# A change to a kernel

A Trainium2 kernel in raw Bass. Each change is traced through the code before it is run; then its result is given, and at the end why.

## The inputs

From the reference program:

~~~python
D_MODEL = 1024
BATCH = 1
SEQ = 512
DEPTH = 2
DEC_BATCH = 8
DEC_SEQ = 8
PAST_LEN = 4096
PAGE_SIZE = 128
N_A_LAYERS = (DEPTH + 1) // 2
N_C_LAYERS = DEPTH // 2
POOL_WINDOWS = (2, 4, 8, 16)
POOL_GROUPS = len(POOL_WINDOWS)
POOL_WIDTH = D_MODEL // 2
POOL_GW = POOL_WIDTH // POOL_GROUPS
POOL_BUF = max(POOL_WINDOWS) - 1
MLSTM_HEADS = 4
MLSTM_WIDTH = D_MODEL // 2
MLSTM_HD = MLSTM_WIDTH // MLSTM_HEADS
MLSTM_CHUNK = 64
CONV_W = 4
MIX_A = POOL_WIDTH + MLSTM_WIDTH
IN_A = 2 * POOL_WIDTH + 5 * MLSTM_WIDTH + 2 * MLSTM_HEADS
NSA_HEADS = 16
NSA_HD = D_MODEL // NSA_HEADS
NSA_KV = 4
NSA_REP = NSA_HEADS // NSA_KV
NSA_WIDTH = NSA_HEADS * NSA_HD
KVW = NSA_KV * NSA_HD
IN_C = NSA_WIDTH + 6 * KVW + 3 * NSA_HEADS + NSA_WIDTH
CMP_STRIDE = 16
CMP_BLOCK = 2 * CMP_STRIDE
SEL_BLOCK = 64
SEL_TOP = 16
WINDOW = 512
ROPE_THETA = 500000.0
ROPE_DIM = NSA_HD // 4
Q_BLOCK = 16
NEG = -1e30
FORCE = 1e4
EPS = 1e-6
kernel_name = "hybrid_pool_mlstm_nsa_decode_step"
~~~

The reference program's inputs, by name, type and shape:

~~~text
x_prompt: float32 [1, 512, 1024]
x_sample: float32 [8, 8, 1024]
c_prompt: float32 [1, 1024]
c_sample: float32 [8, 1024]
state_pool: float32 [1, 8, 15, 512]
state_conv: float32 [1, 8, 3, 1024]
state_C: float32 [1, 8, 4, 128, 128]
state_n: float32 [1, 8, 4, 128]
state_m: float32 [1, 8, 4]
cache_cmp_k: float32 [1, 320, 128, 4, 64]
cache_cmp_v: float32 [1, 320, 128, 4, 64]
cache_sel_k: float32 [1, 320, 128, 4, 64]
cache_sel_v: float32 [1, 320, 128, 4, 64]
cache_win_k: float32 [1, 8, 512, 4, 64]
cache_win_v: float32 [1, 8, 512, 4, 64]
page_table: int32 [8, 32]
a_norm: float32 [1, 1024]
a_ada_w: float32 [1, 1024, 3072]
a_ada_b: float32 [1, 3072]
a_w_in: float32 [1, 1024, 3592]
a_b_if: float32 [1, 8]
a_pool_w: float32 [1, 4, 128, 128]
a_pool_scale: float32 [1, 512]
a_conv_w: float32 [1, 4, 1024]
a_conv_b: float32 [1, 1024]
a_head_norm: float32 [1, 512]
a_w_out: float32 [1, 1024, 1024]
c_norm: float32 [1, 1024]
c_ada_w: float32 [1, 1024, 3072]
c_ada_b: float32 [1, 3072]
c_w_in: float32 [1, 1024, 3632]
c_b_gate: float32 [1, 48]
c_cmp_k_pos: float32 [1, 32]
c_cmp_k_w1: float32 [1, 64, 64]
c_cmp_k_b1: float32 [1, 64]
c_cmp_k_w2: float32 [1, 64, 64]
c_cmp_v_pos: float32 [1, 32]
c_cmp_v_w1: float32 [1, 64, 64]
c_cmp_v_b1: float32 [1, 64]
c_cmp_v_w2: float32 [1, 64, 64]
c_w_out: float32 [1, 1024, 1024]
final_norm: float32 [1024]
~~~

## The kernel

This version passes the check below. Parts that the changes do not touch are left out, as marked.

~~~python
from contextlib import ExitStack
import numpy as np
import concourse.bass as bass
from concourse import mybir
F32 = mybir.dt.float32
I32 = mybir.dt.int32
ALU = mybir.AluOpType
ACT = mybir.ActivationFunctionType
AX = mybir.AxisListType
P = 128
D = 1024
KT = D // P
TP = 512
NB = 8
TS = 8
NS = NB * TS
NT = TP + NS
# ... lines 18 to 20 left out
HD = 128
# ... lines 22 to 26 left out
PAST = PAGES * P
# ... lines 28 to 36 left out
PS = 15 + TS
CL = 3 + TP
CS = 3 + TS
# ... lines 40 to 42 left out
def const_array():
    parts, at = [], 0
# ... lines 45 to 54 left out
    put("block_keep", ((s[:, None] // TS == s[None, :] // TS) & (s[:, None] <= s[None, :])).astype(float))
    put("batch_rows", (s[:, None] // TS == np.arange(NB)[None, :]).astype(float))
# ... lines 57 to 59 left out
    seg[TP::TS] = 0
# ... lines 61 to 64 left out
    half = DH // 8
# ... lines 66 to 74 left out
    tok = np.concatenate([np.arange(TP), PAST + np.tile(np.arange(TS), NB)])
# ... lines 76 to 88 left out
    put("row_token", np.stack([(s[:, None] == b * TS + rows_t[None, :]) for b in range(NB)], 1).reshape(NS, -1).astype(float))
# ... lines 90 to 96 left out
    new = np.stack([np.where((s[None, :] // TS == b) & (s[None, :] % TS <= rows_t[:, None]), 0.0, NEG)
# ... lines 98 to 124 left out
    parts, at = [], 0
# ... lines 126 to 164 left out
def weight_chunks(v):
# ... lines 166 to 172 left out
    kc, vc, ks, vs, kw, vw = (kv_columns(c, 1024 + 256 * n) for n in range(6))
    cols += [kc, vc, ks, kw, vs, vw, head_pairs(c[:, 0:1024]), head_pairs(c[:, 1024 + 1536 + 48:])]
# ... lines 175 to 188 left out
        self.at = {n: i + 1 for i, n in enumerate(self.names)}
# ... lines 190 to 199 left out
def build(nc, v):
    with ExitStack() as ctx:
        def sbuf(name, cols, dt=F32, parts=P):
            return ctx.enter_context(nc.sbuf_tensor(name, [parts, cols], dt))
        def sem(name):
            return ctx.enter_context(nc.semaphore(name))
# ... lines 206 to 213 left out
        ps = ctx.enter_context(nc.psum_tensor("ps", [P, 8, 512], F32))
        ident, ones, eps = fixed[:, 0:P], fixed[:, P:2 * P], fixed[:, 2 * P:2 * P + 1]
# ... lines 216 to 219 left out
        modC = mods[:, 216:432].rearrange("p (k b) -> p k b", b=9)
# ... lines 221 to 247 left out
        proj_done, proj_evac = sem("proj_done"), sem("proj_evac")
        ada_main, ada_parts = sem("ada_main"), sem("ada_parts")
        w_extra = sem("w_extra")
        w_ready = [sem(f"w_ready{i}") for i in range(RING)]
# ... lines 252 to 262 left out
        def project(pe, name, plan, moving, narrow, between=None, ready=None, each_step=None, halves_apart=None):
            seen = set()
            parts_at = [None]
            def add_parts():
# ... lines 267 to 271 left out
                for ct in range(4):
                    last = pe.matmul(out[:, 9 * ct:9 * ct + 9], adap[:, ct * P:ct * P + P], ada_sum, start=True, stop=True)
                last.then_inc(proj_done, 1)
            parts = 0
            for i, (chunk, kind, index) in enumerate(plan):
# ... lines 277 to 302 left out
                if kind == "F":
                    ct = index % 4
# ... lines 305 to 308 left out
                    for k, half, out in steps:
                        if each_step is not None:
                            each_step(i, k, half)
                        last = pe.matmul(out[:, 0:HT], w[:, k, ct * P:ct * P + P], moving[k][:, half * HT:half * HT + HT],
# ... lines 313 to 342 left out
        in_small, in_x, in_n, in_consts = sem("in_small"), sem("in_x"), sem("in_n"), sem("in_consts")
        in_first = sem("in_first")
# ... lines 345 to 374 left out
        class Norm:
            def __init__(self, name, mod, norm, h, sq, std, am):
                self.mod, self.norm, self.h, self.sq, self.std, self.am = mod, norm, h, sq, std, am
                self.squared, self.added = sem(name + "_squared"), sem(name + "_added")
                self.summed, self.rooted = sem(name + "_summed"), sem(name + "_rooted")
                self.scaled, self.h_prompt, self.h_sample = sem(name + "_scaled"), sem(name + "_hp"), sem(name + "_hs")
# ... lines 381 to 398 left out
        def norm_dve(dve, n, mod_evac=0):
# ... lines 400 to 411 left out
            for k in range(0, KT, 2):
                dve.tensor_tensor(n.h[:, k:k + 2], xT[:, k:k + 2], n.std.unsqueeze(1).to_broadcast([P, 2, NT]), ALU.mult).then_inc(n.scaled, 1)
            if mod_evac:
                dve.wait_ge(proj_evac, mod_evac)
            dve.scalar_tensor_tensor(out=n.am, in0=n.mod[:, 8:16, :], scalar=1.0,
                                     in1=n.norm.unsqueeze(2).to_broadcast([P, KT, 9]), op0=ALU.add, op1=ALU.mult).then_inc(n.scaled, 1)
            dve.drain()
            hs = n.h[:, :, TP:NT].rearrange("p k (b t) -> p k b t", b=NB)
            dve.tensor_tensor(hs, hs, n.am[:, :, 1:9].unsqueeze(3).to_broadcast([P, KT, NB, TS]), ALU.mult)
            dve.drain()
            dve.tensor_tensor(hs, hs, n.mod[:, 0:8, 1:9].unsqueeze(3).to_broadcast([P, KT, NB, TS]),
                              ALU.add).then_inc(n.h_sample, 1)
        nA = Norm("normA", modA, sm("a_norm"), hT, qk_, std, amod)
        csil_zero, csilu_done = sem("csil_zero"), sem("csilu_done")
        pads_done, conv_done, conv_free = sem("pads_done"), sem("conv_done"), sem("conv_free")
        pool_mm, gate_done = sem("pool_mm"), sem("gate_done")
        pool_in, pool_out, out_staged, outs = sem("pool_in"), sem("pool_out"), sem("out_staged"), sem("outs")
# ... lines 429 to 432 left out
        with nc.Block() as block:
# ... lines 434 to 486 left out
            def _(act):
# ... lines 488 to 499 left out
                def evac_ada(i, index, mod, bias):
# ... lines 501 to 504 left out
                    act.activation(adap, main, ACT.Copy).then_inc(ada_parts, 1)
                    act.wait_ge(proj_done, u0 + i + 1)
                    for ct in range(4):
                        k = 4 * index + ct
                        last = act.activation(mod[:, k, :], samp[:, 9 * ct:9 * ct + 9], ACT.Identity, bias=bias[:, k:k + 1])
# ... lines 510 to 517 left out
                for i, (chunk, kind, index) in enumerate(plan_a):
                    if i < 4:
                        continue
                    if kind == "A":
                        ours = chunk in W_ADA_A
                        evac_ada(i, index, modA if ours else modC, sm("a_ada_b" if ours else "c_ada_b"))
# ... lines 524 to 528 left out
                    if chunk in (W_QK, W_QK + 1):
                        act.activation(qkE[:, index, 3:3 + HT], main[:, 0:HT], ACT.Copy)
                        act.activation(qkE[:, index, 3 + HT:CL], samp[:, 0:TP - HT], ACT.Copy)
                        last = act.activation(qkE[:, index, CL:].rearrange("p (b j) -> p b j", b=NB)[:, :, 3:CS], s8, ACT.Copy)
                    elif chunk == W_POOL:
                        act.activation(xpE[:, index, 15:15 + HT], main[:, 0:HT], ACT.Copy)
                        act.activation(xpE[:, index, 15 + HT:PL], samp[:, 0:TP - HT], ACT.Copy)
                        last = act.activation(xpE[:, index, PL:].rearrange("p (b j) -> p b j", b=NB)[:, :, 15:PS], s8, ACT.Copy)
# ... lines 537 to 539 left out
                    elif chunk == W_V:
                        m = P if index < 4 else NS
                        last = act.activation(va[0:m, index, :, 0:HD], main[0:m, :].rearrange("p (h e) -> p h e", h=H), ACT.Copy)
# ... lines 543 to 557 left out
            def _(dve):
# ... lines 559 to 569 left out
                def conv(i):
# ... lines 571 to 575 left out
                    xs = qkE[:, i, CL:].rearrange("p (b j) -> p b j", b=NB)
# ... lines 577 to 579 left out
                    dve.tensor_scalar(ys, xs[:, :, 0:TS], cw[:, i, 0:1], cb[:, i:i + 1], ALU.mult, ALU.add)
                    for j in range(1, 4):
# ... lines 582 to 584 left out
                        last = dve.scalar_tensor_tensor(out=ys, in0=xs[:, :, j:j + TS], scalar=cw[:, i, j:j + 1],
# ... lines 586 to 632 left out
                dve.tensor_copy(cstage[:, :, 1:9, :], qkE[:, :, CL:].rearrange("p k (b j) -> p k b j", b=NB)[:, :, :, TS:CS]).then_inc(out_staged, 1)
                dve.tensor_copy(pstage[:, :, 0, :], xpE[:, :, TP:PL])
                dve.tensor_copy(pstage[:, :, 1:9, :], xpE[:, :, PL:].rearrange("p k (b j) -> p k b j", b=NB)[:, :, :, TS:PS]).then_inc(out_staged, 1)
# ... lines 636 to 660 left out
        KS = HD ** -0.5
        in_c, zeroed = sem("in_c"), sem("zeroed")
        win_out = sem("win_out")
        pe_m, act_m, dve_m = sem("pe_mlstm"), sem("act_mlstm"), sem("dve_mlstm")
        hs4 = range(H)
        PE = Order(["stats"] + [("kt", h) for h in hs4] + [n for h in hs4 for n in
                   [("bc", h)] + [("s", h, i) for i in range(5)] + [("pv", h, i) for i in range(5)] + [("cp", h)]
                   + [("cs", h, i) for i in range(3)]] + [("ht", h) for h in hs4])
# ... lines 669 to 679 left out
        with nc.Block() as block:
# ... lines 681 to 701 left out
            def _(pe):
                pe.wait_ge(act_m, AC["rows"])
                pe.wait_ge(dve_m, DV["rows"])
                for t in range(4):
                    pe.transpose(ps[:, 0, t * P:t * P + P], stat_in[:, t * P:t * P + P], ident)
                pe.transpose(ps[0:NS, 1, 0:P], stat_in[:, TP:NT], ident).then_inc(pe_m, PE.one("stats"))
                for h in hs4:
                    if h:
                        pe.wait_ge(dve_m, DV[("wgk", h - 1)])
                    for t in range(4):
                        pe.transpose(ps[:, 6, t * P:t * P + P], qk[:, 4 + h, t * P:t * P + P], ident)
                    pe.transpose(ps[0:NS, 7, 0:P], qk[:, 4 + h, TP:NT], ident).then_inc(pe_m, PE.one(("kt", h)))
                for h in hs4:
# ... lines 715 to 718 left out
                    pe.matmul(ps[:, 1, P:P + NB], head_rows[:, h, :], wi[:, TS - 1:NS:TS], start=True, stop=True)\
# ... lines 720 to 760 left out
                for h in hs4:
                    for t in range(4):
                        pe.transpose(ps[:, 2 * h, t * P:t * P + P], hm[:, t, h, :], ident)
                    pe.transpose(ps[:, 2 * h + 1, 0:NS], hm[0:NS, 4, h, :], ident[0:NS, 0:NS]).then_inc(pe_m, PE.one(("ht", h)))
            @block.scalar
            def _(act):
# ... lines 767 to 774 left out
                for h in hs4:
# ... lines 776 to 780 left out
                    for tt in range(5):
                        m = P if tt < 4 else NS
                        act.wait_ge(pe_m, PE[("pv", h, tt)])
                        act.activation(hm[0:m, tt, h, :], ps[0:m, 4 + tt % 2, 0:HD], ACT.Copy)
                        act.activation(den[0:m, tt * H + h:tt * H + h + 1], ps[0:m, 4 + tt % 2, HD:HD + 1], ACT.Copy)\
                            .then_inc(act_m, AC.one(("hm", h, tt)))
                    act.wait_ge(pe_m, PE[("cp", h)])
                    act.activation(cst[:, h, :], ps[:, 6, 0:129], ACT.Copy).then_inc(act_m, AC.one(("cp", h)))
# ... lines 789 to 791 left out
            def _(dve):
# ... lines 793 to 808 left out
                dve.tensor_tensor(t0[:, TP:NT:TS], t0[:, TP:NT:TS], m0, ALU.max)
# ... lines 810 to 814 left out
                m_last = Mrow[:, TP + TS - 1:NT:TS].unsqueeze(2).to_broadcast([H, NB, TS])
                dve.tensor_scalar(stat_in[64:64 + H, 0:TP], r[:, 0:TP], Mrow[:, TP - 1:TP], None, ALU.subtract)
                dve.tensor_tensor(stat_in[64:64 + H, TP:NT].rearrange(by_b, b=NB), r[:, TP:NT].rearrange(by_b, b=NB), m_last, ALU.subtract)
                dve.tensor_tensor(wi.rearrange(by_b, b=NB), m0.unsqueeze(2).to_broadcast([H, NB, TS]),
# ... lines 819 to 821 left out
                dve.tensor_copy(mst[:, 1:9], t1[:, TP + TS - 1:NT:TS]).then_inc(dve_m, DV.one("rows"))
# ... lines 823 to 826 left out
                for h in hs4:
                    dve.wait_ge(pe_m, PE[("kt", h)])
                    for t in range(4):
                        dve.tensor_scalar(wgk[:, t, h, :], ps[:, 6, t * P:t * P + P], stats[:, t, 64 + h:65 + h], KS, ALU.mult, ALU.mult)
                    dve.tensor_scalar(wgk[0:NS, 4, h, :], ps[0:NS, 7, 0:P], stats[0:NS, 4, 64 + h:65 + h], KS, ALU.mult, ALU.mult)\
# ... lines 832 to 840 left out
                def weights(h, st):
# ... lines 842 to 850 left out
                    dve.scalar_tensor_tensor(out=PTm[0:m, pt_at[st]:pt_at[st] + n], in0=ps[0:m, 2 + st % 2, 0:n], scalar=KS,
                                             in1=e[:, 0:n], op0=ALU.mult, op1=ALU.mult).then_inc(dve_m, DV.one(("p", h, st)))
                for h in hs4:
# ... lines 854 to 860 left out
                    dq = bass.AP(qz.tensor, qz.offset, [qz.ap[0], [NS + TS, NB], [1, TS]])
# ... lines 862 to 866 left out
                    dve.tensor_tensor(wgkz[0:NS], wgk[0:NS, 4, h, :].unsqueeze(1).to_broadcast([NS, NB, HD]),
                                      ca("batch_rows", NS).unsqueeze(2).to_broadcast([NS, NB, HD]), ALU.mult)\
# ... lines 869 to 890 left out
                dve.tensor_tensor(hm3, hm3, den.unsqueeze(2).to_broadcast([P, 5 * H, HD]), ALU.mult)
# ... lines 892 to 899 left out
                dve.tensor_tensor(hm3, hm3, ssq.unsqueeze(2).to_broadcast([P, 5 * H, HD]), ALU.mult).then_inc(dve_m, DV.one("hm"))
# ... lines 901 to 907 left out
        def residual(dve, name, mod, count, after=None):
            for i in range(count):
# ... lines 910 to 916 left out
                dve.tensor_tensor(s8, s8, mod[:, 16 + i, 1:9].unsqueeze(2).to_broadcast([P, NB, TS]), ALU.mult)
# ... lines 918 to 926 left out
        zT = take(KT * NT).rearrange("p (k n) -> p k n", k=KT)
# ... lines 928 to 978 left out
        nC = Norm("normC", modC, sm("c_norm"), hC, None, stdC, amC)
# ... lines 980 to 1011 left out
        in_d, swapped, roped, set_up = sem("in_d"), sem("swapped"), sem("roped"), sem("set_up")
        gate_sum, gate_sig, qblk_done = sem("gate_sum"), sem("gate_sig"), sem("qblk_done")
# ... lines 1014 to 1016 left out
        with nc.Block() as block:
# ... lines 1018 to 1058 left out
            def _(act):
# ... lines 1060 to 1066 left out
                for i, (chunk, kind, index) in enumerate(plan_c):
# ... lines 1068 to 1070 left out
                    if chunk in (W_CC, W_VV):
                        out = vv[:, index, :] if chunk == W_VV else (ccz[:, index, :] if index < 4 else cczs)
                        last = act.activation(out[0:m, :], main[0:m, :], ACT.Copy)
                    elif chunk is None:
                        last = act.activation(gates[0:m, index, :], main[0:m, 0:48], ACT.Copy)
                    else:
                        z = chunk in (W_ZC, W_ZC + 1)
                        out = kk[:, index, :] if chunk == W_KK else (zT if z else qT)[:, index, :]
                        f = ACT.Silu if z else ACT.Copy
# ... lines 1080 to 1085 left out
            def _(dve):
                dve.scalar_tensor_tensor(out=nC.am, in0=nC.mod[:, 8:16, :], scalar=1.0,
                                         in1=nC.norm.unsqueeze(2).to_broadcast([P, KT, 9]), op0=ALU.add, op1=ALU.mult)
                dve.wait_ge(nC.rooted, 3)
                for lo, hi in ((0, P), (P, 2 * P), (TP, NT), (2 * P, 3 * P), (3 * P, TP)):
                    dve.reciprocal(stdC[:, lo:hi], stdC[:, lo:hi])
                    dve.drain()
                    last = dve.tensor_tensor(nC.h[:, :, lo:hi], xT[:, :, lo:hi], stdC[:, lo:hi].unsqueeze(1).to_broadcast([P, KT, hi - lo]),
# ... lines 1094 to 1099 left out
                    dve.tensor_tensor(hs, hs, nC.am[:, :, 1:9].unsqueeze(3).to_broadcast([P, KT, NB, TS]), ALU.mult)
                    dve.drain()
                    dve.tensor_tensor(hs, hs, nC.mod[:, 0:8, 1:9].unsqueeze(3).to_broadcast([P, KT, NB, TS]),
# ... lines 1103 to 1105 left out
                for x, name in enumerate("kv"):
# ... lines 1107 to 1112 left out
                    for g in range(2):
                        rows = slice(g * DH, g * DH + DH)
                        dve.tensor_copy(w1b[rows, x, rows], sm("w1" + name)[rows, :])
                        dve.tensor_copy(w2b[rows, x, rows], sm("w2" + name)[rows, :])
                for g in range(2):
                    rows, o = slice(g * DH, g * DH + DH), g * DH
# ... lines 1119 to 1134 left out
                for gp in range(2):
                    for g2 in range(2):
                        for r in range(R):
                            row = (2 * gp + g2) * 32 + r
                            rows = slice(g2 * DH, g2 * DH + DH)
                            dve.tensor_copy(qblk[rows, gp, :, row:row + 4 * TS - 3:4],
                                            qT[rows, gp * 4 + r, TP:NT].rearrange("p (b t) -> p b t", b=NB))
                dve.wait_ge(proj_evac, u0c + len(plan_c))
                dve.tensor_tensor(gates, gates, sm("b_gate").unsqueeze(1).to_broadcast([P, 5, 48]), ALU.add).then_inc(gate_sum, 1)
# ... lines 1144 to 1162 left out
        def compress_dve_keys(dve, kcT, n, bank, bank2):
            cos = cd("cmp_cos")[:, 0:n].unsqueeze(1).to_broadcast([P, 2, n])
            sin = cd("cmp_sin")[:, 0:n].unsqueeze(1).to_broadcast([P, 2, n])
# ... lines 1166 to 1171 left out
        pe_p, act_p, dve_p = sem("pe_pcmp"), sem("act_pcmp"), sem("dve_pcmp")
# ... lines 1173 to 1175 left out
        with nc.Block() as block:
            @block.tensor
            def _(pe):
# ... lines 1179 to 1192 left out
                for gp in range(2):
                    for g2 in range(2):
                        rows = slice(g2 * DH, g2 * DH + DH)
# ... lines 1196 to 1199 left out
            def _(act):
# ... lines 1201 to 1205 left out
                act.activation(vcP, ps[0:2 * NC_P, 5, 0:P], ACT.Copy).then_inc(act_p, AC2.one("vcs"))
            @block.vector
            def _(dve):
# ... lines 1209 to 1220 left out
                dve.tensor_tensor(g3, ps[:, 2, 0:NB * 48].rearrange("p (b c) -> p b c", b=NB),
                                  cc_("row_head").unsqueeze(1).to_broadcast([P, NB, 48]), ALU.mult)
# ... lines 1223 to 1235 left out
        negm, sums, rs = (take_ring(8).rearrange("p (s h) -> p s h", s=4) for _ in range(3))
# ... lines 1237 to 1252 left out
        in_pm = sem("in_prompt_masks")
        pe_a, act_a, dve_a = sem("pe_attn"), sem("act_attn"), sem("dve_attn")
# ... lines 1255 to 1287 left out
        CR = 4
        SLOT = GP * 512
        pe_c, act_c, dve_c = sem("pe_cmp"), sem("act_cmp"), sem("dve_cmp")
        cring_slots = [spare[:, 0:SLOT], spare[:, SLOT:2 * SLOT], ccz_, constC[:, 0:SLOT]]
        cring = [slot.rearrange("p (q c) -> p q c", q=GP) for slot in cring_slots]
        c_in = [[sem(f"c_in_{eng}{s}") for s in range(CR)] for eng in ("sp", "pool")]
# ... lines 1294 to 1326 left out
        def load_cmp(eng, half, pair):
            ids = page_ids(eng, 1, (2 * pair + half) * GP)
            for d in range(2):
                q = 2 * pair + d
                if q >= CR:
                    eng.wait_ge(pe_c, PC_["pool", (q - CR) // NG, (q - CR) % NG])
                for j in range(2):
                    eng.dma_start(cring[q % CR][:, 2 * half + j, :], v["cmp_pages"][bass.ds(ids[2 * d + j], 1)]
                                  .rearrange("o p c -> (o p) c")).then_inc(c_in[half][q % CR], 16)
        def prompt_cmp_scores(pe, gp):
            for r in range(R):
                for t in range(4):
                    for g2 in range(2):
                        rows, o = slice(g2 * DH, g2 * DH + DH), (r * 4 + t) * NC_P
# ... lines 1341 to 1343 left out
        def prompt_scores(pe, i):
# ... lines 1345 to 1352 left out
            for g2 in range(2):
                rows = slice(g2 * DH, g2 * DH + DH)
# ... lines 1355 to 1357 left out
        def prompt_turn(pe, i):
# ... lines 1359 to 1361 left out
            if t is None:
# ... lines 1363 to 1365 left out
                for t in range(4):
                    m = ((u % 4) * 4 + t) * 2
                    last = pe.transpose(ps[0:2 * NC_P, TB, t * P:t * P + P],
                                        pc[:, u // 4, m:m + 2, :].rearrange("p h n -> p (h n)"), ident)
# ... lines 1370 to 1372 left out
            for h in range(2):
                if i >= 1 + h:
                    pe.wait_ge(act_a, AC3[("e", i - 1, h)] if h in heads_of(i - 1) else AC3[("e", i - 2, h)])
                for n in range(t + 1):
                    last = pe.transpose(ps[:, TB + h, n * P:n * P + P], Pb[:, tile_no[i] % 4, h, n * P:n * P + P], ident)
                last.then_inc(pe_a, PE3.one(("t", i, h)))
        def prompt_values(pe, i):
            u, t, br = steps[i]
            pe.wait_ge(act_a, AC3[("e", i, heads_of(i)[-1])])
            if t is None:
                if u:
                    pe.wait_ge(dve_a, DV3[("o", u - 1)])
                for g2 in range(2):
                    rows = slice(g2 * NC_P, g2 * NC_P + NC_P)
# ... lines 1387 to 1402 left out
        def prompt_turned(act, i):
            u, t, br = steps[i]
            if t is None:
                act.wait_ge(pe_a, PE3[("t", i, 0)])
                act.activation(pcT[0:2 * NC_P, u % 2, :], ps[0:2 * NC_P, TB, :], ACT.Copy).then_inc(act_a, AC3.one(("e", i, 0)))
                return
            s = (t + 1) * P
            for h in range(2):
# ... lines 1411 to 1413 left out
                act.activation(PTb[:, tile_no[i] % 3, h, 0:s], ps[:, TB + h, 0:s], ACT.Copy).then_inc(act_a, AC3.one(("e", i, h)))
# ... lines 1415 to 1433 left out
        def prompt_cmp_mask(dve, gp):
            dve.wait_ge(pe_a, PE3["sc%d" % gp])
            add = pcmp_add.rearrange("p (t n) -> p t n", t=4).unsqueeze(1).to_broadcast([P, R, 4, NC_P])
# ... lines 1437 to 1440 left out
        def prompt_cmp_max(dve, gp):
# ... lines 1442 to 1446 left out
            dve.tensor_tensor(pc[:, gp], pc[:, gp], pcs[:, gp, :].unsqueeze(2).to_broadcast([P, 32, NC_P]), ALU.subtract)\
                .then_inc(dve_a, DV3.one("cm%d" % gp))
        def prompt_cmp_probs(dve, gp):
# ... lines 1450 to 1460 left out
            dve.tensor_tensor(pc[:, gp], pc[:, gp], pcs[:, gp, :].unsqueeze(2).to_broadcast([P, 32, NC_P]), ALU.mult)\
                .then_inc(dve_a, DV3.one("cp%d" % gp))
        def prompt_gate(dve, u):
            last_step = max(i for i in ends_unit if ends_unit[i] == u)
            dve.wait_ge(pe_a, PE3[("pv", last_step)])
            dve.tensor_tensor(zT[:, u, 0:TP], ps[:, OB, :], zT[:, u, 0:TP], ALU.mult).then_inc(dve_a, DV3.one(("o", u)))
        def pe_pool(pe, n, g):
            half, q = g // 4, g % 4
            at = n * NG + g
            for h in range(2):
                pe.wait_ge(c_in[h][at % CR], 32 * (at // CR + 1))
# ... lines 1472 to 1475 left out
            page = cring[at % CR]
# ... lines 1477 to 1489 left out
        def pe_rows_turn(pe, n, half):
# ... lines 1491 to 1493 left out
            for c in range(4):
                last = pe.transpose(ps[:, XB, c * P:c * P + P], rows_[:, half, c * P:c * P + P], ident)
# ... lines 1496 to 1512 left out
        def pe_scores_c(pe, n):
            pe.wait_ge(dve_c, DC_["kcb", n])
            pe.wait_ge(act_c, AC_["vcs", n])
            for gp in range(2):
                rows = slice(gp * DH, gp * DH + DH)
                last = pe.matmul(ps[rows, XB, 0:NCMP], qblk[:, gp, n, rows], kcT[:, gp, 0:NCMP], start=True, stop=True)
            last.then_inc(pe_c, PC_.one(("sc", n)))
        def pe_probs_c(pe, n):
# ... lines 1521 to 1523 left out
            pe.transpose(ps[:, XB, 256:256 + P], Pc[:, 0:P], ident)
            pe.transpose(ps[0:NCMP - P, XB, 256 + P:256 + 2 * P], Pc[:, P:NCMP], ident).then_inc(pe_c, PC_.one(("pt", n)))
# ... lines 1526 to 1573 left out
        def act_rows(act, n, half):
# ... lines 1575 to 1577 left out
            act.activation(rows_[:, half, :], ps[:, half, :], ACT.Copy).then_inc(act_c, AC_.one(("rows", n, half)))
        def act_values_c(act, n):
            act.wait_ge(pe_c, PC_["vc", n])
            act.activation(vcs[:, 0, :], ps[:, XB, 0:KVW], ACT.Copy)
            act.activation(vcs[0:NCMP - P, 1, :], ps[0:NCMP - P, XB, KVW:2 * KVW], ACT.Copy).then_inc(act_c, AC_.one(("vcs", n)))
# ... lines 1583 to 1588 left out
        def act_probs_c(act, n):
            act.wait_ge(pe_c, PC_["pt", n])
            act.activation(PcT[:, 0, :], ps[:, XB, 256:256 + P], ACT.Copy)
            act.activation(PcT[0:NCMP - P, 1, :], ps[0:NCMP - P, XB, 256 + P:256 + 2 * P], ACT.Copy).then_inc(act_c, AC_.one(("pt", n)))
# ... lines 1593 to 1612 left out
        def dve_keys(dve, n, swapped_weights):
            x = ps[:, XB, 0:2 * NCMP].rearrange("p (c n) -> p c n", c=2)
            turn = cd("cmp_sin" if swapped_weights else "cmp_cos").unsqueeze(1).to_broadcast([P, 2, NCMP])
# ... lines 1616 to 1648 left out
            dve.match_replace(score2, best, score, -1.0)
            dve.drain()
            dve.max(best2, score2)
            dve.drain()
            dve.match_replace(score, best2, score2, -1.0)
            dve.drain()
            dve.tensor_scalar(drop_all[:, n, :], score, 0.0, NEG, ALU.is_ge, ALU.mult).then_inc(dve_c, DC_.one(("sel", n)))
            dve.drain()
        def dve_fill(dve, n, s, slot):
            old, new, at = n >= 1, n < NB, (s, slot)
            if at == (1, "b") and old:
                dve_keys(dve, n - 1, False)
            if at == (2, "b") and old:
                dve_keys(dve, n - 1, True)
            if at == (4, "b") and old:
                dve_max_c(dve, n - 1)
            if at == (5, "a") and old:
                dve_probs_c(dve, n - 1)
            if at == (5, "b") and new:
                dve_pooled(dve, n, 0)
            if at == (7, "a") and old:
                dve_out_c(dve, n - 1)
            if at == (7, "b") and old:
                dve_select(dve, n - 1)
            if at == (8, "a") and new:
                dve_pooled(dve, n, 1)
        KR, KS = 8, 16
        NL = NG + 1
        SS = qk_c[:, 0:PAST + NS + TP + NS]
        SNEW, SWIN, SWNEW = PAST, PAST + NS, PAST + NS + TP
        HALF = SLOT // 2
        qk_free = qk_c[:, PAST + TP + 2 * NS:PAST + TP + 2 * NS + SLOT]
        def halves(areas):
            return [area[:, h * HALF:h * HALF + HALF] for area in areas for h in range(2)]
        ring_halves = halves([wring_[:, s * SLOT:(s + 1) * SLOT] for s in range(6)])
        k_homes = halves([cring_slots[0], cring_slots[1]]) + ring_halves[0:4]
        v_homes = halves([cring_slots[2], cring_slots[3]]) + ring_halves[4:8] + halves([vv_[:, 0:SLOT], qk_free]) + ring_halves[8:12]
        PTr = ph_[:, 0:3 * TP].rearrange("p (s n) -> p s n", s=3)
        top[0] = mark_end
        o_row, mxs, negmax, sums_, rsum = take(DH), take(11), take(2), take(22), take(2)
        sums11 = sums_.rearrange("p (b c) -> p b c", b=2)
# ... lines 1690 to 1696 stand in the diff
        JS = list(range(NG)) + [NG + 1, NG]
        NJ = len(JS)
        LAST = NJ - 1
        scored, kept, maxed = sem("sel_scored"), sem("sel_kept"), sem("sel_maxed")
        exped, turned, copied = sem("sel_exped"), sem("sel_turned"), sem("sel_copied")
        valued, combined = sem("sel_valued"), sem("sel_combined")
        tile_in, tile_done, tile_added = sem("out_tile_in"), sem("out_tile_done"), sem("out_tile_added")
        so_turned, so_gated = sem("so_turned"), sem("so_gated")
        def keys_home(n, i):
            return k_homes[(n * NL + i) % KR]
        def values_home(n, i):
            return v_homes[(n * NL + i) % KS]
        def wait_home(eng, n, i):
            at = n * NL + i
            if at < CR:
                eng.wait_ge(pe_c, PC_["pool", NB - 1, CR + 2 + at // 2])
            elif at < KR:
                eng.wait_ge(pe_a, PE3["pv", U - 1])
            else:
                eng.wait_ge(scored, (at - KR) // NL * NJ + (at - KR) % NL + 1)
            if KS - CR <= at < KS:
                eng.wait_ge(dve_c, DC_["sel", NB - 1])
            if at >= KS:
                n0, i0 = (at - KS) // NL, (at - KS) % NL
                eng.wait_ge(valued, n0 * NJ + JS.index(i0) + 1)
        def bring(eng, n, i, half, lo, cols, src):
            k, vals, done = keys_home(n, i)[:, lo:lo + cols], values_home(n, i)[:, lo:lo + cols], kv_in[half][(n * NL + i) % KS]
            if vals.offset > k.offset:
                both = bass.AP(k.tensor, k.offset, [list(k.ap[0]), [vals.offset - k.offset, 2], [1, cols]])
                eng.dma_start(both, src.rearrange("p (x c) -> p x c", x=2)).then_inc(done, 16)
            else:
                eng.dma_start(k, src[:, 0:cols]).then_inc(done, 16)
                eng.dma_start(vals, src[:, cols:2 * cols]).then_inc(done, 16)
        def load_kv(eng, half, n, pair):
            ids = page_ids(eng, 0, ((n * (NG // 2) + pair) * 2 + half) * GP)
            for d in range(2):
                i = 2 * pair + d
                wait_home(eng, n, i)
                for j in range(2):
                    bring(eng, n, i, half, (2 * half + j) * KVW, KVW,
                          v["kv_pages"][bass.ds(ids[2 * d + j], 1)].rearrange("o p c -> (o p) c"))
# ... lines 1738 to 1740 left out
        def pe_scores(pe, n, i):
            if i <= NG:
                pe.wait_ge(kv_in[0][(n * NL + i) % KS], kv_total[0, n, i])
                if i < NG:
                    pe.wait_ge(kv_in[1][(n * NL + i) % KS], kv_total[1, n, i])
# ... lines 1746 to 1764 left out
        def pe_turn(pe, n, at):
# ... lines 1766 to 1770 left out
            if j == NG + 1:
                pe.transpose(bank[0:NS, 0:P], SS[:, SNEW:SNEW + NS], ident)
                last = pe.transpose(bank[0:NS, P:2 * P], SS[:, SWNEW:SWNEW + NS], ident)
            else:
                o = j * TP if j < NG else SWIN
                for q in range(4):
                    last = pe.transpose(bank[:, q * P:q * P + P], SS[:, o + q * P:o + q * P + P], ident)
            last.then_inc(turned, 1)
        def pe_values(pe, n, at):
# ... lines 1780 to 1784 left out
            def add(x, m, at_row, values, start, stop):
                for g in range(G):
                    rows, o = slice(32 * g, 32 * g + 32), at_row + 32 * g
# ... lines 1788 to 1798 left out
        def act_exp(act, n, at):
# ... lines 1800 to 1806 left out
            for o, w, which, c, sign in parts:
                last = act.activation(SS[:, o:o + w], SS[:, o:o + w], ACT.Exp, scale=sign, bias=negmax[:, which:which + 1],
                                      accum_out=sums11[:, n % 2, c:c + 1])
            last.then_inc(exped, 1)
        def act_turned(act, n, at):
# ... lines 1812 to 1814 left out
            if JS[at] == NG + 1:
                last = act.activation(PTr[0:NS, at % 3, 0:2 * P], ps[0:NS, 4 + at % 2, 0:2 * P], ACT.Copy)
            else:
                last = act.activation(PTr[:, at % 3, :], ps[:, 4 + at % 2, :], ACT.Copy)
            last.then_inc(copied, 1)
        new3 = cd("new_add").rearrange("p (b s) -> p b s", b=NB)
        def dve_scores(dve, n, i):
# ... lines 1822 to 1825 left out
            if i < NG:
                keep = drop_all[:, n, 8 * i:8 * i + 8].unsqueeze(2).to_broadcast([P, 8, 64])
                dve.tensor_tensor_reduce(SS[:, i * TP:i * TP + TP].rearrange("p (k n) -> p k n", k=8), bank.rearrange("p (k n) -> p k n", k=8),
                                         keep, -1.0, 3.0e38, ALU.add, ALU.min, mxs[:, i:i + 1]).then_inc(kept, 1)
            elif i == NG:
                dve.tensor_tensor_reduce(SS[:, SWIN:SWIN + TP], bank, cd("win_add"), -1.0, 3.0e38, ALU.add, ALU.min,
                                         mxs[:, NG + 1:NG + 2]).then_inc(kept, 1)
            else:
                dve.scalar_tensor_tensor(out=SS[:, SNEW:SNEW + NS], in0=bank[:, 0:NS], scalar=drop_all[:, n, NSEL - 1:NSEL],
                                         in1=new3[:, n, :], op0=ALU.add, op1=ALU.add)
                dve.tensor_tensor(SS[:, SWNEW:SWNEW + NS], bank[:, NS:2 * NS], new3[:, n, :], ALU.add).then_inc(kept, 1)
                dve.drain()
                dve.tensor_reduce(mxs[:, NG:NG + 1], SS[:, SNEW:SNEW + NS], AX.X, ALU.max, negate=True)
                dve.tensor_reduce(mxs[:, NG + 2:NG + 3], SS[:, SWNEW:SWNEW + NS], AX.X, ALU.max, negate=True)
                dve.drain()
                if n:
                    dve.wait_ge(exped, n * NJ)
                dve.tensor_reduce(negmax[:, 0:1], mxs[:, 0:NG + 1], AX.X, ALU.min)
                dve.tensor_reduce(negmax[:, 1:2], mxs[:, NG + 1:NG + 3], AX.X, ALU.min).then_inc(maxed, 1)
        def dve_combine(dve, n):
            dve.wait_ge(valued, n * NJ + NJ)
            if n >= 2:
                dve.wait_ge(so_turned, n - 1)
            dve.tensor_reduce(rsum[:, 0:1], sums11[:, n % 2, 0:NG + 1], AX.X, ALU.add)
            dve.tensor_reduce(rsum[:, 1:2], sums11[:, n % 2, NG + 1:NG + 3], AX.X, ALU.add)
            dve.tensor_scalar(o_row, oc_all[:, n, :], grow[:, n, 0:1], None, ALU.mult)
            dve.drain()
            dve.tensor_scalar(rsum, rsum, 1e-30, None, ALU.max)
            dve.drain()
            dve.reciprocal(rsum, rsum)
            dve.drain()
            dve.tensor_tensor(rsum, rsum, grow[:, n, 1:3], ALU.mult)
            for x in range(2):
                dve.drain()
                dve.scalar_tensor_tensor(out=o_row, in0=ps[:, OB, x * DH:x * DH + DH], scalar=rsum[:, x:x + 1],
                                         in1=o_row, op0=ALU.mult, op1=ALU.add)
            dve.drain()
            for x in range(2):
                last = dve.tensor_scalar(oS[:, n % 2, x * DH:x * DH + DH], o_row, 1.0, None, ALU.mult)
            last.then_inc(combined, 1)
            dve.drain()
        f_acc, f_sq = kcT_[:, 0:TP], kcT_[:, TP:2 * TP]
        f_std = w12_[:, 0:NT]
        xs = xT[:, :, TP:NT]
        f_sqs = SS[:, 0:KT * NS].rearrange("p (k n) -> p k n", k=KT)
        last_w = [keys_home(NB - 1, 1 + ct).rearrange("p (k c) -> p k c", k=KT) for ct in range(KT)]
        last_in = [sem(f"last_tiles_in{i}") for i in range(4)]
# ... lines 1873 to 1878 stand in the diff
                pe.wait_ge(dve_a, DV3["o", 7])
            else:
                pe.wait_ge(tile_added, n)
            for k in range(KT):
                last = pe.matmul(ps[:, 0, :], tile_w[:, k, :], zT[:, k, 0:TP], start=(k == 0), stop=(k == KT - 1))
            last.then_inc(tile_done, 1)
        def pe_out_turn(pe, n):
            pe.wait_ge(combined, n + 1)
            if n:
                pe.wait_ge(so_gated, n)
            pe.transpose(ps[:, 1, 0:P], oS[:, n % 2, :], ident).then_inc(so_turned, 1)
        def dve_out_gate(dve, n):
            dve.wait_ge(so_turned, n + 1)
            for g2 in range(2):
                rows = slice(g2 * DH, g2 * DH + DH)
                got = ps[rows, 1, 0:P].rearrange("p (c h t r) -> p c h r t", c=2, h=2, t=TS)[:, :, g2]
                z = zT[rows, :, TP + n * TS:TP + n * TS + TS].rearrange("p (c r) t -> p c r t", c=2)
                last = dve.tensor_tensor(z, got, z, ALU.mult)
            last.then_inc(so_gated, 1)
        def dve_out_tile(dve, n):
            dve.wait_ge(tile_done, n + 1)
            dve.scalar_tensor_tensor(out=xT[:, n, 0:TP], in0=ps[:, 0, :], scalar=modC[:, 16 + n, 0:1], in1=xT[:, n, 0:TP],
                                     op0=ALU.mult, op1=ALU.add).then_inc(tile_added, 1)
        def dve_square(dve, n):
            dve.drain()
            dve.tensor_tensor(f_sq if n else f_acc, xT[:, n, 0:TP], xT[:, n, 0:TP], ALU.mult).then_inc(f_squares, 1)
            if n:
                dve.drain()
                dve.tensor_tensor(f_acc, f_acc, f_sq, ALU.add).then_inc(f_squares, 1)
        with nc.Block() as block:
            @block.sync
            def _(sp):
                sp.dma_start(pmask, v["prompt_masks"]).then_inc(in_pm, 16)
                for pair in range(NB * NG // 2):
                    load_cmp(sp, 0, pair)
                for n in range(NB):
                    for pair in range(NG // 2):
                        load_kv(sp, 0, n, pair)
                        if pair == 1:
                            sp.wait_ge(*((tile_done, n) if n else (pe_c, PC_["turn", NB - 1, 1])))
                            sp.dma_start(lohi_[:, 0:1024], v["out_tiles"][n]).then_inc(tile_in, 16)
                    load_window(sp, n)
                for i in range(4):
                    sp.wait_ge(scored, (NB - 1) * NJ + 2 * i + 3)
                    for h in range(2):
                        sp.dma_start(keys_home(NB - 1, 1 + 2 * i + h), v["out_tiles"][2 * i + h]).then_inc(last_in[i], 16)
# ... lines 1925 to 1929 left out
                store(sp, y[:, :, TP:NT], xT[:, :, TP:NT])
                sp.wait_ge(outs, n_outs[0])
            @block.gpsimd
            def _(pool):
                for pair in range(NB * NG // 2):
                    load_cmp(pool, 1, pair)
                for n in range(NB):
                    for pair in range(NG // 2):
                        load_kv(pool, 1, n, pair)
                pool.wait_ge(win_out, 32 * NB)
            @block.tensor
            def _(pe):
                prompt_cmp_scores(pe, 0)
                prompt_cmp_scores(pe, 1)
                for i in range(U + SU):
                    if i < U and is_tile[i]:
                        prompt_scores(pe, i)
                    pe_fill(pe, i // SU, i % SU, "a")
                    if 2 <= i < U + 2:
                        prompt_turn(pe, i - 2)
                    pe_fill(pe, i // SU, i % SU, "b")
                    if 3 <= i < U + 3:
                        prompt_values(pe, i - 3)
                    pe_fill(pe, i // SU, i % SU, "c")
                for i in range(NJ):
                    pe_scores(pe, 0, i)
                for n in range(NB):
                    pe_out_tile(pe, n)
                    if n:
                        pe_out_turn(pe, n - 1)
                    for at in range(NJ + 1):
                        if at <= LAST:
                            pe_turn(pe, n, at)
                        if at >= 1:
                            pe_values(pe, n, at - 1)
                        if n < NB - 1 and at >= 2:
                            pe_scores(pe, n + 1, at - 2)
                        if n == NB - 1 and at == 5:
                            pe.wait_ge(f_squares, 2 * KT - 1)
                            pe.wait_ge(tile_added, KT)
                            pe.matmul(ps[:, 0, :], ones, f_acc, start=True, stop=True).then_inc(f_summed, 1)
# ... lines 1971 to 1988 stand in the diff
            def _(act):
                def cmp_exp(gp):
                    act.wait_ge(dve_a, DV3["cm%d" % gp])
                    act.activation(pc[:, gp], pc[:, gp], ACT.Exp).then_inc(act_a, AC3.one("cexp%d" % gp))
                cmp_exp(0)
                for i in range(U + SU):
                    act_fill(act, i // SU, i % SU, "first")
                    if 2 <= i < U + 2:
                        prompt_turned(act, i - 2)
                    act_fill(act, i // SU, i % SU, "a")
                    if i < U and is_tile[i]:
                        prompt_exp(act, i)
                    act_fill(act, i // SU, i % SU, "b")
                    if i == 5:
                        cmp_exp(1)
                for n in range(NB):
                    act_exp(act, n, 0)
                    for at in range(NJ):
                        if at < LAST:
                            act_exp(act, n, at + 1)
# ... lines 2009 to 2014 stand in the diff
            def _(dve):
                dve.wait_ge(in_pm, 16)
                prompt_cmp_mask(dve, 0)
                prompt_cmp_mask(dve, 1)
                prompt_cmp_max(dve, 0)
                prompt_cmp_probs(dve, 0)
                for i in range(U + SU):
                    if i - 4 in ends_unit:
                        prompt_gate(dve, ends_unit[i - 4])
                    if i < U and is_tile[i]:
                        prompt_max(dve, i)
                    dve_fill(dve, i // SU, i % SU, "a")
                    if 1 <= i <= U and is_tile[i - 1]:
                        prompt_normalise(dve, i - 1)
                    dve_fill(dve, i // SU, i % SU, "b")
                    if i == 3:
                        prompt_cmp_max(dve, 1)
                    if i == 6:
                        prompt_cmp_probs(dve, 1)
                for i in range(NJ):
                    dve_scores(dve, 0, i)
                for n in range(NB):
                    if n:
                        dve_combine(dve, n - 1)
                    dve_out_tile(dve, n)
                    if n:
                        dve_out_gate(dve, n - 1)
                    for i in range(NJ):
                        if n < NB - 1:
                            dve_scores(dve, n + 1, i)
                        if i == 3:
                            dve_square(dve, n)
                dve_combine(dve, NB - 1)
                dve_out_gate(dve, NB - 1)
                dve.wait_ge(f_rooted, 1)
                dve.reciprocal(f_std[:, 0:TP], f_std[:, 0:TP])
                dve.drain()
                for k in range(KT):
                    last = dve.scalar_tensor_tensor(out=xT[:, k, 0:TP], in0=xT[:, k, 0:TP], scalar=sm("final_norm")[:, k:k + 1],
# ... lines 2054 to 2068 stand in the diff
                dve.wait_ge(s_rooted, 1)
                dve.reciprocal(f_std[:, TP:NT], f_std[:, TP:NT])
                dve.drain()
                dve.tensor_tensor(xs, xs, f_std[:, TP:NT].unsqueeze(1).to_broadcast([P, KT, NS]), ALU.mult).then_inc(s_out, 1)
def feature_pages(a):
    n, t = a.shape[:2]
    return a.reshape(n, t, 2, 2, DH).transpose(0, 3, 4, 2, 1).reshape(n, P, 2 * t)
def by_queue(pages):
    return pages.reshape(NB, PAGES // 8, 2, 2, 2).transpose(0, 1, 3, 2, 4).reshape(1, -1)
def cmp_pages(v):
    return np.concatenate([v[f"cache_cmp_{x}"][0].reshape(-1, P, KVW) for x in "kv"], axis=2)
def kernel(**inputs):
    import concourse.bacc as bacc
    from concourse.bass_utils import run_bass_kernel_spmd
    v = {k: np.ascontiguousarray(np.asarray(a)) for k, a in inputs.items()}
    const = const_array()
    cut = CONST["tok_cos"][0]
    tokens = np.concatenate([v["x_prompt"][0], v["x_sample"].reshape(NS, D)], axis=0)
    arrays = {
        "small": small_array(v),
        "fixed": np.concatenate([np.eye(P), np.ones((P, P)), np.full((P, 1), EPS),
                                 np.arange(P)[:, None] % 32 == np.arange(1 + NB)[None, :]], axis=1).astype(np.float32),
        "constA": const[:, :cut],
        "constC": const[:, cut:CONST["second part"]],
        "constD": const[:, CONST["second part"]:CONST["third part"]],
        "pool_masks": const[:, CONST["third part"]:CONST["fourth part"]],
        "prompt_masks": const[:, CONST["fourth part"]:],
        "x": tokens.T.reshape(KT, P, NT).transpose(1, 0, 2).reshape(P, -1),
        "narrow": narrow_weights(v).reshape(P, -1),
        "pool_w": v["a_pool_w"][0].transpose(1, 0, 2).reshape(P, -1),
        "weights": weight_chunks(v),
        "out_tiles": out_tiles(v),
        "page_table": np.concatenate([by_queue(v["page_table"]),
                                      by_queue(v["page_table"].reshape(NB, 2, 4, 4).transpose(0, 1, 3, 2))], axis=0),
        "cmp_pages": cmp_pages(v),
        "kv_pages": np.concatenate([feature_pages(v["cache_sel_k"][0]), v["cache_sel_v"][0].reshape(-1, P, KVW)], axis=2),
        "win_kv": np.concatenate([feature_pages(v["cache_win_k"][0]),
                                  v["cache_win_v"][0].reshape(NB, 4, P, KVW).transpose(0, 2, 1, 3).reshape(NB, P, 4 * KVW)],
                                 axis=2),
        "state_C": v["state_C"][0].transpose(2, 0, 1, 3).reshape(P, NB * H, HD),
    }
# ... lines 2110 to 2128 left out
    res = [y[None, :TP], y[TP:].reshape(NB, TS, D), pool_p, pool_s, conv_p, conv_s,
           o["C_p"].transpose(1, 0, 2)[None, None], o["C_s"].reshape(P, NB, H, HD).transpose(1, 2, 0, 3)[None],
           n[:, :H].T[None, None], n[:, H:].reshape(P, NB, H).transpose(1, 2, 0)[None], m[:, 0][None, None], m[:, 1:].T[None]]
    def tokens_of(part, lo):
        p = o[part + "_p"][:, :, lo:lo + KVW].transpose(1, 0, 2).reshape(1, 1, TP, G, DH)
        return [p, o[part + "_s"][:, lo:lo + KVW].reshape(1, NB, TS, G, DH)]
    def keys(t):
        k = o["kk"][:, t:t + 2].reshape(2, DH, 2, NT).transpose(3, 2, 0, 1).reshape(NT, G, DH)
        return [k[None, None, :TP], k[TP:].reshape(1, NB, TS, G, DH)]
# ... lines 2138 to 2140 left out
    for new, old in ((keys(2), wk), (tokens_of("vv", KVW), wv)):
        res += [new[0], np.concatenate([old[:, :, TS:], new[1]], axis=2)]
    return tuple(np.ascontiguousarray(a) for a in res)
~~~

## The check

Each version is built for the chip and then run in the instruction-level simulator with its race detector on. The run must end, and the outputs must be finite and agree with the reference within bounds. A version can fail by a data race, a semaphore race, a deadlock, NaN or inf, wrong values, a read of memory that it has not written, or a refusal by the build. The simulator fills memory that was never written with NaN and refuses most reads of bytes that still belong to an earlier tile.

## Change 1, to the kernel above

~~~diff
--- before.py
+++ after.py
@@ -1690,7 +1690,7 @@
         kv_in = [[sem(f"kv_in_{eng}{s}") for s in range(KS)] for eng in ("sp", "pool")]
         kv_total, kv_count = {}, [[0] * KS, [0] * KS]
         for at in range(NB * NL):
-            pieces = 2 if v_homes[at % KS].offset < k_homes[at % KR].offset and (at // CR) % 2 == 0 else 1
+            pieces = 1 if v_homes[at % KS].offset > k_homes[at % KR].offset else 2
             for h in range(2):
                 kv_count[h][at % KS] += 16 * pieces * (2 if at % NL < NG else 1 - h)
                 kv_total[h, at // NL, at % NL] = kv_count[h][at % KS]
@@ -1873,6 +1873,8 @@
         f_squares, f_summed, f_rooted = sem("f_squares"), sem("f_summed"), sem("f_rooted")
         s_done, s_squares, s_summed, s_rooted = sem("s_done"), sem("s_squares"), sem("s_summed"), sem("s_rooted")
         f_out, s_out = sem("f_out"), sem("s_out")
+        s_rows, s_copied = sem("s_rows"), sem("s_copied")
+        s_tok = SS[:, KT * NS:KT * NS + TP]
         def pe_out_tile(pe, n):
             pe.wait_ge(tile_in, 16 * (n + 1))
             if n == 0:
@@ -1971,18 +1973,23 @@
                     if n < NB - 1:
                         pe_scores(pe, n + 1, LAST)
                 pe_out_turn(pe, NB - 1)
+                for i in range(4):
+                    pe.wait_ge(last_in[i], 32)
+                pe.wait_ge(so_gated, NB)
+                for ct in range(4):
+                    for k in range(KT):
+                        for half in range(2):
+                            last = pe.matmul(ps[half * NS:half * NS + NS, 2 + half, ct * P:ct * P + P], zT[:, k, TP:NT],
+                                             last_w[4 * half + ct][:, k, :], start=(k == 0), stop=(k == KT - 1))
+                last.then_inc(s_rows, 1)
+                pe.wait_ge(s_copied, 1)
                 for ct in range(KT):
-                    pe.wait_ge(last_in[ct // 2], 32)
-                    if ct == 0:
-                        pe.wait_ge(so_gated, NB)
-                    out = ps[:, 2 + ct // 4, ct % 4 * NS:ct % 4 * NS + NS]
-                    for k in range(KT):
-                        last = pe.matmul(out, last_w[ct][:, k, :], zT[:, k, TP:NT], start=(k == 0), stop=(k == KT - 1))
-                    if ct % 4 == 3:
-                        last.then_inc(s_done, 1)
+                    rows = slice(ct // 4 * NS, ct // 4 * NS + NS)
+                    last = pe.transpose(ps[:, 5, ct * NS:ct * NS + NS], s_tok[rows, ct % 4 * P:ct % 4 * P + P], ident[rows, rows])
+                last.then_inc(s_done, 1)
                 for k in range(KT):
-                    if k % 4 == 0:
-                        pe.wait_ge(s_squares, k // 4 + 1)
+                    if k == 0:
+                        pe.wait_ge(s_squares, 1)
                     last = pe.matmul(ps[:, 4, 0:NS], ones, f_sqs[:, k, :], start=(k == 0), stop=(k == KT - 1))
                 last.then_inc(s_summed, 1)
             @block.scalar
@@ -2009,6 +2016,11 @@
                         act_turned(act, n, at)
                 act.wait_ge(f_summed, 1)
                 act.activation(f_std[:, 0:TP], ps[:, 0, :], ACT.Sqrt, scale=1.0 / D, bias=eps[:, 0:1]).then_inc(f_rooted, 1)
+                act.wait_ge(s_rows, 1)
+                for half in range(2):
+                    rows = slice(half * NS, half * NS + NS)
+                    last = act.activation(s_tok[rows, :], ps[rows, 2 + half, :], ACT.Copy)
+                last.then_inc(s_copied, 1)
                 act.wait_ge(s_summed, 1)
                 act.activation(f_std[:, TP:NT], ps[:, 4, 0:NS], ACT.Sqrt, scale=1.0 / D, bias=eps[:, 0:1]).then_inc(s_rooted, 1)
             @block.vector
@@ -2054,15 +2066,13 @@
                                                     in1=f_std[:, 0:TP], op0=ALU.mult, op1=ALU.mult)
                     if k % 4 == 3:
                         last.then_inc(f_out, 1)
-                for h in range(2):
-                    ks = slice(4 * h, 4 * h + 4)
-                    dve.wait_ge(s_done, h + 1)
-                    got = ps[:, 2 + h, 0:4 * NS].rearrange("p (k b t) -> p k b t", k=4, b=NB)
-                    dve.tensor_tensor(got, got, modC[:, 16 + 4 * h:20 + 4 * h, 1:9].unsqueeze(3).to_broadcast([P, 4, NB, TS]), ALU.mult)
-                    dve.drain()
-                    dve.tensor_tensor(xs[:, ks], xs[:, ks], ps[:, 2 + h, 0:4 * NS].rearrange("p (k n) -> p k n", k=4), ALU.add)
-                    dve.drain()
-                    dve.tensor_tensor(f_sqs[:, ks], xs[:, ks], xs[:, ks], ALU.mult).then_inc(s_squares, 1)
+                dve.wait_ge(s_done, 1)
+                got = ps[:, 5, :].rearrange("p (k b t) -> p k b t", k=KT, b=NB)
+                dve.tensor_tensor(got, got, modC[:, 16:24, 1:9].unsqueeze(3).to_broadcast([P, KT, NB, TS]), ALU.mult)
+                dve.drain()
+                dve.tensor_tensor(xs, xs, ps[:, 5, :].rearrange("p (k n) -> p k n", k=KT), ALU.add)
+                dve.drain()
+                dve.tensor_tensor(f_sqs, xs, xs, ALU.mult).then_inc(s_squares, 1)
                 dve.drain()
                 for k in range(KT):
                     dve.tensor_scalar(xs[:, k], xs[:, k], sm("final_norm")[:, k:k + 1], None, ALU.mult)
~~~

### Trace

1. The hunks in order, with constants TP = 512, NS = 64, KT = 8, P = 128.
 - Hunk 1: `pieces`, the count behind `kv_total` for the `kv_in` semaphores, gets a new rule.
 - Hunk 2: new semaphores `s_rows` and `s_copied`; new view `s_tok = SS[:, 512:1024]`.
 - Hunk 3 (PE): the last sample projection now writes token rows into bank 2 (partitions 0-63) and bank 3 (partitions 64-127), then eight transposes of `s_tok` write bank 5. `s_done` goes to 1; the wait on `s_squares` is for 1.
 - Hunk 4 (ACT): two copies move banks 2 and 3 to `s_tok`, then `s_copied`.
 - Hunk 5 (DVE): two half passes over banks 2 and 3 become one pass over bank 5, with one `s_squares` increment.

2. Does `pieces` still agree with `bring`? `bring` issues one DMA when `vals.offset > k.offset`, else two; the new line has the same comparison. At `at % 8` = 0..3 the old rule compared the offsets too. At 4..7 the key home is `ring_halves[0:4]` and the value home is `ring_halves[4:8]` or `[8:12]`, later in the same ring, so the new rule gives 1 and so did the old. For `lo` > 0 both offsets shift equally. The totals are unchanged.

3. Which weights does `last_w` hold? `keys_home(7, 1 + ct)` has index 7*9 + 1 + ct = 64 + ct, and modulo 8 that is ct. SP loads tiles 2i and 2i+1 with 16 each on `last_in[i]`, so 32 is the full count for each of the four semaphores. PE waits for all four before its first matmul, so all eight tiles have landed.

4. Shapes of the new projection: stationary `zT[:, k, TP:NT]` is [128, 64], moving `last_w[4*half + ct][:, k, :]` is [128, 128], output [64, 128]. First trip: ct 0, k 0, half 0 writes partitions 0-63, bank 2, columns 0-127. Next, half 1 writes partitions 64-127 of bank 3. Middle trip: ct 2, k 3 adds to columns 256-383. Last trip: ct 3, k 7, half 1 ends columns 384-511 of bank 3. The output starts, 0 and 64, are legal column tiles. The product is tokens by channels, with channel tile 4*half + ct, as intended.

5. Can one group's `start` damage another? The two groups open together are in different banks. Within bank 2, ct 1 starts after ct 0 has had k = 7. Clearing bits leaves ct 0's data alone, and nothing adds to it later. This closes.

6. Are banks 2 and 3 free? The score writer's bank lines are left out. DVE finishes all `dve_scores(7, i)` before `dve_out_gate(7)`, and `pe.wait_ge(so_gated, NB)` stands before the first matmul. It covers both `zT` and DVE's earlier bank reads. ACT's work on those scores fed the `exped` and `copied` chain before the tail.

7. Who owns `SS[:, 512:1024]` when ACT writes `s_tok`? It held the scores for j = 1. Their last printed reader is `pe_turn(7, 1)`, earlier on PE than the matmul that increments `s_rows`. The Trainium skill's TensorE page says matmuls complete in program order, and ACT waits for `s_rows` 1. `f_sqs` is columns 0-511, disjoint. Each half writes all 512 columns of its 64 rows, so all of `s_tok` is written before `pe.wait_ge(s_copied, 1)` passes. ACT's increment is on the second copy of a strict FIFO engine.

8. Who used bank 5 last? `pe_turn` at 9 writes bank 4 + 9 % 2 = 5, and `act_turned` reads it. The new ACT copies come later on ACT, and PE waits for `s_copied`. No engine still reads bank 5 when the transposes start. Bank 4 takes the `ones` matmul as before.

9. Transposes, by hand. ct = 0..3: `rows` = 0:64, input [64, 128], identity `ident[0:64, 0:64]`, output [128, 64] at columns 0, 64, 128, 192 of bank 5. ct = 4..7: `rows` = 64:128, identity `ident[64:128, 64:128]`, output at columns 256 to 448. Both operands start on the same partition, and that identity block is a true identity. Channel tile ct lands in column block ct, so the values are right.

10. Is anything wrong with these eight as neighbours on PE? ct = 3 contracts over partitions 0-63, row tile 0. ct = 4 contracts over partitions 64-127, row tile 64. The row tile follows the SBUF start partition. Each has 128 output partitions, so both write all four quadrants of bank 5. No wait or other instruction stands between them.

11. Does in-order completion on PE cover that pair? The TensorE page says matmuls on different row groups run concurrently, with starts about 4 ns apart. The Trainium skill's PSUM page says different row tiles may not access the same bank at the same time, that software must synchronise them, and that two such writes of one tiling mode into one bank × quadrant raise `PSUM_COLLISION`. Disjoint columns (192-255 against 256-319) do not help, since a bank is one RAM per partition. Completion order does not keep the writes apart. The sole semaphore, `last.then_inc(s_done, 1)`, comes after ct = 7. This suspicion stands as a PSUM bank conflict between ct = 3 and ct = 4.

12. Did the removed code have this pair? Its `pe.matmul(out, last_w[ct][:, k, :], zT[:, k, TP:NT])` contracted over all 128 partitions, so it had a single row tile. The new projection in step 4 also uses all 128 rows. The conflict comes only from the split of `s_tok` by partition halves feeding one bank.

13. DVE tail: `got` is 8*8*8 = 512 columns of bank 5, and `modC[:, 16:24, 1:9]` broadcasts to the same shape. Each operation has one PSUM and one SBUF input. Drains separate the multiply, the add and the square. `f_sqs` is written after `s_done`, when PE has read all of `SS`.

14. Deadlock? PE waits for `last_in`, then `so_gated` 8. ACT passes `f_summed` from PE's at = 5 step, then `s_rows`. PE then gets `s_copied`, DVE gets `s_done` 1, PE gets `s_squares` 1, and ACT gets `s_summed`. The removed second counts of `s_done` and `s_squares` have no printed waiter left. No cycle forms.

15. Weighing: counts, values, memory ownership and semaphores close. What remains is the pair of adjacent transposes from row tiles 0 and 64 into bank 5 over the same quadrants. Their order is fixed on every schedule, and nothing separates them. The uncertain part is whether the check flags overlap between two instructions of one engine. The forecast is a bank conflict at ct = 3 against ct = 4.

Verdict before the run: it fails with a data race (chance of passing: 42 in 100).

### Result

The version failed with a data race.

~~~text
PsumBankConflict: PSUM bank conflict (core 0): PE WRITE(ps) and the earlier PE WRITE(ps) both use PSUM bank 5, partitions 0-31, and nothing orders them: the earlier instruction is PE instruction #5032 and engine PE is only synchronized with PE instructions through #5028. PSUM collision: two Tensor Engine matmuls from different row tiles (stationary operands at SBUF partitions 0 and 64, tiling mode 64x128) write the same PSUM bank quadrant (partitions 0-127 and 0-127) without ordering. The PE array runs different row tiles of one tiling mode concurrently; on trn2 this is NRT error 1004 (PSUM_COLLISION) at 4 or more fp32 columns per matmul and silently wrong sums at 1-2 columns.
Prior Instruction I-15838 :  PE Matmult out=[dt.float32@ps_set+2752:[[4096, 128], [1, 64]]] in=[dt.float32@fixed_set:[[266, 64], [1, 64]], dt.float32@arena_set+25513:[[34112, 64], [1, 128]]] start_tensor_calc=True stop_tensor_calc=True is_transpose=True tile_size=(64, 128) tile_position=(0, 0) 
Current Instruction I-15839 :  PE Matmult out=[dt.float32@ps_set+2816:[[4096, 128], [1, 64]]] in=[dt.float32@fixed_set+17088:[[266, 64], [1, 64]], dt.float32@arena_set+2208297:[[34112, 64], [1, 128]]] start_tensor_calc=True stop_tensor_calc=True is_transpose=True tile_size=(64, 128) tile_position=(64, 0) 
~~~

## Trying a fix

Steps 10 and 11 found this fault. Prior I-15838 is ct = 3 (columns 192-255, stationary partition 0) and current I-15839 is ct = 4 (columns 256-319, partition 64). Both write bank 5, and no PE wait separates them; a completion wait between the halves supplies the order.

~~~diff
--- before.py
+++ after.py
@@ -1986,6 +1986,9 @@
                 for ct in range(KT):
                     rows = slice(ct // 4 * NS, ct // 4 * NS + NS)
+                    if ct == 4:
+                        pe.wait_ge(s_done, 1)
                     last = pe.transpose(ps[:, 5, ct * NS:ct * NS + NS], s_tok[rows, ct % 4 * P:ct % 4 * P + P], ident[rows, rows])
-                last.then_inc(s_done, 1)
+                    if ct % 4 == 3:
+                        last.then_inc(s_done, 1)
                 for k in range(KT):
                     if k == 0:
@@ -2067,5 +2070,5 @@
                     if k % 4 == 3:
                         last.then_inc(f_out, 1)
-                dve.wait_ge(s_done, 1)
+                dve.wait_ge(s_done, 2)
                 got = ps[:, 5, :].rearrange("p (k b t) -> p k b t", k=KT, b=NB)
                 dve.tensor_tensor(got, got, modC[:, 16:24, 1:9].unsqueeze(3).to_broadcast([P, KT, NB, TS]), ALU.mult)
~~~

PE starts ct = 4 only after ct = 3 has completed and raised s_done to 1. The second increment follows that wait in PE order, so it cannot race with it. DVE waits for 2 and reads all eight blocks. PE waits only for its own earlier work, so no cycle forms. The remaining risk is a later fault in the new tail that the first message hid, such as ownership of banks 2 and 3. Chance of passing: 88 in 100.

The patched version passed the check.

The run confirms that a PE wait between the two row tiles closes the fault, and that an `s_done` count of 2 suits DVE; the patched version was not run on a chip. The patch cures the fault. It gives up the overlap of ct = 3 and ct = 4 and keeps the rest of the change. Contracting each transpose over all 128 partitions of `s_tok` would be another place to mend, with the DVE reads rearranged to match.

## Why change 1 failed

The deciding rule is in the message and in the Trainium skill's PSUM page: different row tiles of one tiling mode may not write one bank × quadrant unordered. Before the change, this tail used 128-partition operands throughout, so it had a single row tile.

A chip would be harmed: that page measured error 1004 at 4 or more fp32 columns, and these writes have 64. This kernel on a chip was not run.

The trace in hindsight. Step 11 decided it, built on the row tiles found in step 10.

Step 13 is false in "Each operation has one PSUM and one SBUF input": the square `dve.tensor_tensor(f_sqs, xs, xs, ALU.mult)` takes both inputs from SBUF. Nothing follows from it.

The open doubt of step 15, whether overlap between two instructions of one engine is flagged, is settled: it is. Step 6 rested partly on left-out bank lines for the scores, and step 8 on those for `pe_turn`; the patched version keeps the same projection and bank 5, and the simulator raised nothing there.

To carry over. When a change splits a transpose or matmul by partition halves, list each operand's start partition and each output's bank, and look for TensorE writes from different row tiles of one tiling mode into one bank × quadrant, adjacent or not, with neither a wait for the earlier write's completion nor an explicit drain between them. Disjoint columns and in-order completion do not make them safe.
